# A change to a kernel

A Trainium2 kernel in raw Bass. Each change is traced through the code before it is run; then its result is given, and at the end why.

## The inputs

From the reference program:

~~~python
D_MODEL = 1024
BATCH = 1
SEQ = 1024
DEPTH = 1
RWKV_HEAD = 64
D_RWKV = D_MODEL // 2
N_RWKV_HEADS = D_RWKV // RWKV_HEAD
DECAY_LORA = 64
AAA_LORA = 64
GATE_LORA = 160
LN_X_EPS = 64e-5
D_CONV = D_MODEL // 2
CONV_WIDTH = 3
N_MEM = 256
N_XHEADS = 4
XHEAD_DIM = D_MODEL // N_XHEADS
D_FF = 4 * D_MODEL
RMS_EPS = 1e-6
SPLITS = (D_RWKV, D_RWKV, D_RWKV, DECAY_LORA, AAA_LORA, GATE_LORA,
          D_CONV, D_CONV, D_CONV,
          D_MODEL, D_MODEL)
D_IN = sum(SPLITS)
RWKV_COLS = 3 * D_RWKV + DECAY_LORA + AAA_LORA + GATE_LORA
CHUNK = 64
SB_BLOCK = 128
EPS = 1e-6
DN_HEADS = 4
DN_DK = 128
DN_DV = 128
DN_CONV = 4
SB_HEADS = 8
SB_DH = 64
DN_WIDTH = DN_HEADS * DN_DV
SB_WIDTH = SB_HEADS * SB_DH
N_BRANCH = 2
A_QKV1 = 2 * DN_HEADS * DN_DK + DN_WIDTH
A_Z1 = A_QKV1 + DN_WIDTH
A_B1 = A_Z1 + DN_HEADS
A_A1 = A_B1 + DN_HEADS
B_QKV1 = A_A1 + 3 * SB_WIDTH
B_Z1 = B_QKV1 + SB_WIDTH
G1 = B_Z1 + N_BRANCH * D_MODEL
PROJ_WIDTH = G1
_drawn_inputs = setup_inputs
def setup_inputs(seed=0):
    out = dict(first_inputs(seed))
    for name, value in second_inputs(seed + 1).items():
        if name != "x":
            out[name + "_2"] = value
    return out
def setup_inputs(seed=0):
    import zlib
    import numpy as np
    out = dict(_drawn_inputs(seed))
    spreads = {}
    factors = {'b_gate': 8.0,
     'w_lora_w': 8.0,
     'a0': 5.452,
     'k_k': 3.851,
     'k_a': 3.616,
     'ln_x_w': 3.795,
     'ln_x_b': 8.0,
     'norm_xattn': 8.0,
     'norm_mem': 6.83,
     'norm_gain_2': 4.627,
     'b_gate_2': 8.0,
     'dn_out_gain_2': 8.0,
     'sb_q_gain_2': 8.0,
     'sb_k_gain_2': 8.0}
    for name, (base, spread) in spreads.items():
        noise = np.random.default_rng([zlib.crc32(name.encode()), seed]).standard_normal(out[name].shape)
        drawn = base * np.exp(spread * noise) if base else spread * noise
        out[name] = __import__('jax').numpy.asarray(drawn.astype(out[name].dtype))
    for name, factor in factors.items():
        out[name] = (out[name] * factor).astype(out[name].dtype)
    return out
~~~

## The kernel

This version passes the check below. Parts that the changes do not touch are left out, as marked.

~~~python
from contextlib import ExitStack
import concourse.bass as bass
from concourse import mybir
F32 = mybir.dt.float32
F32R = mybir.dt.float32r
ALU = mybir.AluOpType
ACT = mybir.ActivationFunctionType
AX_X = mybir.AxisListType.X
P = 128
SEQ = 1024
HALF = 512
D = 1024
KT = D // P
N_MEM = 256
# ... lines 15 to 29 left out
def wait(eng, sem, value):
    if not (isinstance(value, int) and value <= 0):
        eng.wait_ge(sem, value)
# ... lines 33 to 41 left out
    def wait(self, eng, value=None):
        wait(eng, self.sem, self.total + self.shift if value is None else value)
# ... lines 44 to 60 left out
    def __init__(self, core, sources, turns, shift=0):
        self.core, self.sources, self.turns, self.shift = core, sources, turns, shift
# ... lines 63 to 154 left out
    def split(self, pool, beside=None):
# ... lines 156 to 200 left out
class LateNorm:
# ... lines 202 to 207 left out
    def begin(self):
        self.rounded, self.split, self.squared, self.added = (self.c.sem(f"{self.name}_{n}")
                                                              for n in ("rounded", "split", "squared", "added"))
        self.totalled, self.summed, self.made = (self.c.sem(f"{self.name}_{n}") for n in ("totalled", "summed", "made"))
    def round(self, act, k):
        c = self.c
        act.activation(self.dst[0][:, k], c.x[:, k], ACT.Copy, scale=self.gain(k)).then_inc(self.rounded, 1)
# ... lines 215 to 221 left out
    def dve_rest(self, dve, k):
        c = self.c
        hi, lo = self.dst
        dve.wait_ge(self.rounded, k + 1)
# ... lines 226 to 297 left out
    c.ident = sb("ident", [P, P])
# ... lines 299 to 311 left out
    c.ps = ctx.enter_context(nc.psum_tensor("ps", [P, 8, HALF], F32))
# ... lines 313 to 398 left out
    turned, copied = c.sem("out_turned"), c.sem("out_copied")
# ... lines 400 to 422 left out
def mlp(c):
# ... lines 424 to 429 left out
    taken, squared, rounded = c.sem("hid_taken"), c.sem("hid_squared"), c.sem("hid_rounded")
# ... lines 431 to 437 left out
    def build(norm, late):
# ... lines 439 to 444 left out
        with nc.Block() as block:
# ... lines 446 to 480 left out
            def _(act):
                for g, (w_up, w_down) in enumerate(streams):
                    def turn(i):
                        for u in range(2):
                            k = bass.ds(i * 2 + u, 1)
                            n = (g * pairs + i) * 4 + 2 * u
                            for h in range(2):
                                act.wait_ge(squared, n + (h + 1))
                                act.copy(hid_hi[:, k, h * HALF:(h + 1) * HALF].rearrange("p a n -> p (a n)"),
                                         relu[:, h]).then_inc(rounded, 1)
# ... lines 491 to 496 left out
            def _(dve):
# ... lines 498 to 500 left out
                for g, (w_up, w_down) in enumerate(streams):
                    def up_turn(i):
                        for u in range(2):
# ... lines 504 to 514 left out
                            for h in range(2):
                                dve.wait_ge(rounded, n + (h + 1))
# ... lines 517 to 545 left out
HEAD = 64
# ... lines 547 to 549 left out
TILES = SEQ // P
# ... lines 551 to 568 left out
def rwkv_features(c):
# ... lines 570 to 593 left out
    copied, mixed, cleared = c.sem("rw_copied"), c.sem("rw_mixed"), c.sem("rw_cleared")
# ... lines 595 to 606 left out
    def build(following, tail):
        weights.begin()
        with nc.Block() as block:
# ... lines 610 to 642 left out
            def _(pe):
# ... lines 644 to 661 left out
                def key_totals(i):
                    pe.wait_ge(squared, i + 1)
                    pe.wait_ge(lora_taken, 6 * i + 6)
                    for t in range(TILES):
                        last = pe.matmul(c.ps[:, 6, 2 * t:2 * t + 2], sq[:, t * P:(t + 1) * P], sides, start=True, stop=True,
                                         skip_group_check=True)
                    last.then_inc(totalled, 1)
                def key_factors(i):
                    pe.wait_ge(inverted, 2 * i + 2)
                    for t in range(TILES):
                        for g in range(2):
                            one = factor[:, 2 * t + g:2 * t + g + 1].broadcast_to([P, HEAD])
# ... lines 674 to 696 left out
            def _(act):
# ... lines 698 to 705 left out
                def decay_and_rate(i, h):
# ... lines 707 to 709 left out
                    act.activation(log_w[:, cut], c.ps[:, 6], ACT.Sigmoid, bias=vec(c, "w0", i)).then_inc(lora_taken, 1)
                    act.activation(a_gate[:, cut], c.ps[:, 7], ACT.Sigmoid, bias=vec(c, "a0", i)).then_inc(lora_taken, 1)
                def copy(i, n):
                    weights.done(act, i, n)
                    if n:
                        wait(act, stored[("r_t", "v_t")[n - 1]], 16 * i)
                    act.copy(plain[n][:, 0:1], c.eps[:, 3:4]).then_inc(copied, 1)
                    act.activation(plain[n][:, 1:SEQ + 1], both(2 * n), ACT.Copy,
                                   scale=vec(c, "mu_shift", i + order[n])).then_inc(copied, 1)
                stage(0)
                tail.act_copy(act, plain[2], vec(c, "mu_shift", 14))
                for i in range(CT):
# ... lines 722 to 735 left out
                    act.activation(factor[:], c.ps[:, 6, 0:2 * TILES], ACT.Sqrt, bias=c.eps[:, 3:4]).then_inc(rooted, 1)
                    act.wait_ge(decayed, i + 1)
                    act.activation(l_prev[:], l_prev[:], ACT.Exp, scale=DECAY).then_inc(exps, 1)
                    act.activation(e_neg[:], l_b[:], ACT.Exp, scale=-DECAY).then_inc(negated, 1)
                    act.wait_ge(negated, i + 1)
                    act.activation(l_b[:], l_b[:], ACT.Exp, scale=DECAY).then_inc(exps, 1)
# ... lines 742 to 837 left out
        self.ident, self.upper, self.upper_eq = (tile[:, PER_BLOCK + n] for n in range(3))
# ... lines 839 to 862 left out
        cut = slice(h * P, (h + 1) * P)
        last = pe.matmul(banks[0][:, cut], n_t[:, h], t[:, h], start=True, stop=True)
# ... lines 865 to 868 left out
        cut = slice(h * P, (h + 1) * P)
        if n < LEVELS - 1:
            pe.matmul(banks[1][:, cut], t_t[:, h], x[:, h], start=True, stop=True)
        last = pe.matmul(banks[2][:, cut], x[:, h], t_t[:, h], start=True, stop=True)
# ... lines 873 to 881 left out
    for bank, buf, which in ((banks[1], t, 0), (banks[2], t_t, 1)):
# ... lines 883 to 912 left out
    def wait(self, eng, i):
        eng.wait_ge(self.loaded[i % 2], 64 * (i // 2 + 1))
def rwkv_scan(c, following, first_in):
    nc = c.nc
    ps = c.ps
# ... lines 918 to 929 left out
    both, columns_first = [P, 2, CT, BLOCK], [P, CT, 2, BLOCK]
    a_r, k_in, b_in = first_in.a_r, first_in.k, first_in.b
# ... lines 932 to 951 left out
    products, masked, copied, filled = (c.sem(f"scan_{n}") for n in ("products", "masked", "copied", "filled"))
# ... lines 953 to 963 left out
    def copy(eng, name, i):
        if i >= 0:
            eng.wait_ge(copied, act_count[name, i])
# ... lines 967 to 977 left out
    with nc.Block() as block:
# ... lines 979 to 1013 left out
        def _(pool):
# ... lines 1015 to 1030 left out
            def ident_into(dst):
                one = c.ones[:, 0:BLOCK].unsqueeze(1).broadcast_to([P, 2 * CT, BLOCK])
                pool.tensor_tensor(dst[:].rearrange("p b c n -> p (b c) n"), m.ident.unsqueeze(1).broadcast_to([P, 2 * CT, BLOCK]),
                                   one, ALU.mult).then_inc(filled, 1)
# ... lines 1035 to 1059 left out
        def _(pe):
# ... lines 1061 to 1072 left out
            def scores(i):
                first_in.wait(pe, i)
                for turned_side in range(2):
                    for ct in range(CT):
                        for g, b in ((0, 0), (1, 1), (1, 0), (0, 1)):
                            a, bb = a_r[rows[g], i % 3, ct, 0, rows[b]], b_in[rows[g], i % 2, ct, rows[b]]
                            lhs, rhs = (bb, a) if turned_side else (a, bb)
                            last = pe.matmul(ps[rows[b], 6 - g, (far_column if turned_side else column)(ct)], lhs, rhs, start=True,
                                             stop=True, skip_group_check=True)
                last.then_inc(products, 1)
            def x_products(i):
                q = i % 2
                for ct in range(CT):
                    for c_, b in ((0, 0), (1, 1), (1, 0), (0, 1)):
                        last = pe.matmul(ps[rows[c_], b, column(ct)], ab[rows[b], c_, ct], t[q][rows[b], ct, c_], start=True, stop=True,
                                         skip_group_check=True)
# ... lines 1089 to 1104 left out
            def from_state(i, b):
                q, a = i % 2, i % 3
                for ct in range(CT):
                    cut = column(ct)
                    for g in range(2):
                        pe.matmul(ps[rows[1 - g], 3, cut], a_r[rows[g], a, ct, 0, rows[b]], state[rows[g], ct], start=ct == 0, stop=False,
                                  skip_group_check=True)
                    for g in range(2):
                        pe.matmul(ps[rows[g], 4, cut], state[rows[g], ct], a_r[rows[g], a, ct, 1, rows[b]], start=ct == 0, stop=False,
                                  skip_group_check=True)
                    for g in range(2):
                        pe.matmul(ps[rows[1 - g], 3, cut], ar[q][rows[g], b, ct, 0], nat["v"][q][rows[g], b, ct], start=False, stop=True,
                                  skip_group_check=True)
                    for g in range(2):
                        last = pe.matmul(ps[rows[g], 4, cut], nat["v"][q][rows[g], b, ct], ar[q][rows[g], b, ct, 1], start=False, stop=False,
                                         skip_group_check=True)
                last.then_inc(products, 1)
            def solved(i, b):
# ... lines 1123 to 1128 left out
                for ct in range(CT):
                    for g in range(2):
                        own = rows[1 - g]
                        last = pe.matmul(ps[own, 4, far_column(ct)], t_t[q][own, b, ct], u[own, ct], start=False, stop=True,
                                         skip_group_check=True)
                last.then_inc(products, 1)
            def to_state(i, b):
                q = i % 2
                copy(pe, f"sa{b}", i)
                for ct in range(CT):
                    for g in range(2):
                        own = rows[1 - g]
                        pe.matmul(ps[rows[g], 3, far_column(ct)], nat["b"][q][own, b, ct], sa[own, ct], start=False, stop=True,
                                  skip_group_check=True)
                for ct in range(CT):
                    for g in range(2):
                        own = rows[1 - g]
                        last = pe.matmul(ps[rows[g], 4, column(ct)], sa[own, ct], rb[q][own, b, ct], start=False, stop=True,
                                         skip_group_check=True)
# ... lines 1148 to 1343 left out
BRANCH = KT * SEQ * 4
def place(buf, i, h):
    return buf[:, bass.ds(i, 1), h * HALF:(h + 1) * HALF].rearrange("p a n -> p (a n)")
class RwkvOutput:
    def __init__(self, c):
# ... lines 1349 to 1353 left out
        self.summed, self.made, self.rounded, self.split = (c.sem(f"ro_{n}") for n in ("summed", "made", "rounded", "split"))
# ... lines 1355 to 1359 left out
        cut = slice(h * HALF, (h + 1) * HALF)
# ... lines 1361 to 1364 left out
        cut = slice(h * HALF, (h + 1) * HALF)
# ... lines 1366 to 1379 left out
    def act_after(self, act, i, h):
        act.wait_ge(self.summed, i * 4 + (2 * h + 2))
        wait(act, self.made, i * 2 + h)
        act.activation(self.root[:], self.c.ps[:, 5], ACT.Sqrt, bias=self.c.eps[:, 1:2], scale=1.0 / HEAD).then_inc(self.rooted, 1)
    def act_late(self, act, i, h):
        act.wait_ge(self.made, i * 2 + (h + 1))
        apart(self.c, act)
        act.copy(place(self.c.br_hi, i, h), self.dev[:]).then_inc(self.rounded, 1)
    def dve(self, dve, i, h):
# ... lines 1389 to 1405 left out
        dve.wait_ge(self.rounded, i * 2 + (h + 1))
        dve.tensor_tensor(place(c.br_lo, i, h), dev, place(c.br_hi, i, h).bitcast(F32), ALU.subtract).then_inc(self.split, 1)
class DeltaOutput:
    def __init__(self, c):
# ... lines 1410 to 1413 left out
        self.loaded, self.made, self.rounded, self.split = (c.sem(f"do_{n}") for n in ("loaded", "made", "rounded", "split"))
# ... lines 1415 to 1418 left out
        cut = slice(h * HALF, (h + 1) * HALF)
# ... lines 1420 to 1433 left out
    def act_after(self, act, i, h):
        act.wait_ge(self.summed, i * 2 + (h + 1))
        act.activation(self.root[:], self.c.ps[:, 4], ACT.Sqrt, bias=self.c.eps[:, 0:1], scale=1.0 / P).then_inc(self.rooted, 1)
    def act_late(self, act, i, h):
        act.wait_ge(self.made, i * 2 + (h + 1))
        apart(self.c, act)
        act.copy(place(self.c.br_hi, i, h), self.o[:]).then_inc(self.rounded, 1)
    def dve(self, dve, i, h):
# ... lines 1442 to 1449 left out
        dve.wait_ge(self.rounded, i * 2 + (h + 1))
        dve.tensor_tensor(place(c.br_lo, i, h), o, place(c.br_hi, i, h).bitcast(F32), ALU.subtract).then_inc(self.split, 1)
class ShortConv:
    def __init__(self, c, side, following):
# ... lines 1454 to 1459 left out
        self.copied, self.product, self.ended, self.made, self.rounded, self.split = (
            c.sem(f"conv_{n}") for n in ("copied", "product", "ended", "made", "rounded", "split"))
# ... lines 1462 to 1484 left out
    def act(self, act):
        c = self.c
        act.wait_ge(self.side.split, 2 * CT)
        def turn(i):
# ... lines 1489 to 1492 left out
            for h in range(2):
                act.wait_ge(self.made, i * 2 + (h + 1))
                apart(c, act)
                act.copy(place(c.br_hi, i + CT, h), self.y[h][:]).then_inc(self.rounded, 1)
        rolled(act, CT, turn)
    def dve(self, dve):
        c, v = self.c, self.c.v_steps
        def turn(i):
# ... lines 1501 to 1521 left out
            for h in range(2):
                dve.wait_ge(self.rounded, i * 2 + (h + 1))
                dve.tensor_tensor(place(c.br_lo, i + CT, h), self.y[h][:], place(c.br_hi, i + CT, h).bitcast(F32),
                                  ALU.subtract).then_inc(self.split, 1)
        rolled(dve, CT, turn, v)
def gates(c, name, w_in, first_column, bias):
# ... lines 1528 to 1532 left out
    def build(side, sig, after=None, late=None, following=lambda sp, weights: None):
# ... lines 1534 to 1543 left out
        with nc.Block() as block:
# ... lines 1545 to 1618 left out
            def _(act):
                def turn(i):
                    for u in range(per):
# ... lines 1622 to 1632 left out
                        act.activation(sig[u % len(sig)],
                                       fresh[:] if late else c.ps[:, 2 * (u % 2):2 * (u % 2) + 2].rearrange("p b n -> p (b n)"),
                                       ACT.Sigmoid, bias=vec(c, bias, i * 2 + (u // 2 + (u % 2) * KT))).then_inc(gated, 1)
# ... lines 1636 to 1661 left out
def merge(c, name, w_a, w_b):
    nc = c.nc
    top, low = w_a.rearrange("(k p) n -> p k n", p=P), w_b.rearrange("(k p) n -> p k n", p=P)
    weights = Weights(c, [lambda i, u=u: tuple(w[:, :, bass.ds(i * (2 * P) + u * P, P)] for w in (top, low)) for u in range(2)],
# ... lines 1666 to 1670 left out
    def build(following):
# ... lines 1672 to 1677 left out
        rounded, split = ([c.sem(f"{name}_{n}{h}") for h in range(2)] for n in ("rounded", "split"))
        with nc.Block() as block:
# ... lines 1680 to 1707 left out
            def _(pe):
                def turn(i):
                    for u in range(2):
# ... lines 1711 to 1716 left out
                        weights.multiply(pe, u, [c.ps[:, b], c.ps[:, b + 1]], c.br_hi, c.br_lo, kts=range(KT // 2))
                        weights.multiply(pe, u, [c.ps[:, b + 2], c.ps[:, b + 3]], c.br_hi, c.br_lo,
# ... lines 1719 to 1727 left out
            def _(act):
                def turn(i):
                    for u in range(2):
                        for h in range(2):
                            act.wait_ge(made[h], i * 2 + (u + 1))
                            apart(c, act)
                            act.copy(place(c.h_hi, i * 2 + u, h), gates[u][0][:, h]).then_inc(rounded[h], 1)
# ... lines 1735 to 1738 left out
            def _(dve):
                def turn(i):
                    for u in range(2):
# ... lines 1742 to 1749 left out
                        for h in range(2):
                            dve.wait_ge(rounded[h], i * 2 + (u + 1))
# ... lines 1752 to 1804 left out
class Start:
    FIRST = 2
    def __init__(self, c):
# ... lines 1808 to 1810 left out
        self.mem_hi = at(c, 0, "mem_hi", [P, KT, N_MEM], F32R)
        self.mem_lo = at(c, 8192, "mem_lo", [P, KT, N_MEM], F32R)
        self.mem_t = at_h(c, 32768, "mem_t", [P, KT, N_MEM])
        self.junk = [at_h(c, 4096 * (1 + n), f"squares{n}", [P, D]) for n in range(2)]
        self.sums = at(c, 65536 + 4 * PER_BLOCK * P + 4 * N_MASKS * BLOCK, "square_sums", [P, 2 + TILES])
        self.vectors = Vectors(c)
        self.x_in = [c.sem(f"x_loaded{t}") for t in range(len(self.tiles))]
        self.turned, self.copied, self.squared = c.sem("tile_turned"), c.sem("tile_copied"), c.sem("tile_squared")
# ... lines 1819 to 1829 left out
    def pool(self, pool):
# ... lines 1831 to 1839 left out
        for buf, value in ((c.ident, 0.0), (c.ones, 1.0), (c.ones_64, 1.0), (c.upper, 1.0),
# ... lines 1841 to 1845 left out
        pool.affine_select(out=c.ident[:], in_=c.ident[:], compare_op=ALU.not_equal, fill=1.0, base=0,
# ... lines 1847 to 1856 left out
    def turn(self, pe, t):
# ... lines 1858 to 1860 left out
        for k in range(KT):
            last = pe.transpose(c.ps[:, 2 * (t % 2) + k // 4, (k % 4) * P:(k % 4 + 1) * P], self.xin[:, t, k * P:(k + 1) * P],
                                c.ident[:])
        last.then_inc(self.turned, 1)
    def pe(self, pe):
# ... lines 1866 to 1871 left out
        for s in range(2):
            last = pe.transpose(c.ps[:, 4, s * P:(s + 1) * P], self.vectors.rows[:, s, :], c.ident[:])
# ... lines 1874 to 1876 left out
    def square(self, act, t):
        act.wait_ge(self.x_in[t], 16)
        wait(act, self.squared, t - 1)
        act.activation(self.junk[t % 2][:], self.xin[:, t], ACT.Square, accum_out=self.sums[:, t:t + 1]).then_inc(self.squared, 1)
# ... lines 1881 to 1892 left out
    def copy(self, dve, t):
        c = self.c
        dve.wait_ge(self.turned, t + 1)
        dst = c.x[:, :, (t - 2) * P:(t - 1) * P] if t > 1 else self.mem_t[:, :, t * P:(t + 1) * P]
        dve.tensor_copy(dst, c.ps[:, 2 * (t % 2):2 * (t % 2) + 2, :].rearrange("p b (k n) -> p (b k) n", n=P)).then_inc(self.copied, 1)
# ... lines 1898 to 1910 left out
class MemoryKeys:
    TILES = 16
    RAW = 4
    def __init__(self, c, start):
# ... lines 1915 to 1919 left out
        self.keys = at_h(c, 32768 + 20480, "mem_keys", [P, KT, N_MEM])
        self.values = at(c, 0, "mem_values", [P, 2, D])
        scratch(c, "mem_k", [KT, P, N_MEM])
        scratch(c, "mem_v", [2, P, D])
        self.loaded = [c.sem(f"kv_loaded{s}") for s in range(self.RAW)]
        self.rounded, self.split, self.done = c.sem("kv_rounded"), c.sem("kv_split"), c.sem("kv_done")
# ... lines 1926 to 1939 left out
    def round(self, act, j):
        act.wait_ge(self.loaded[j % self.RAW], 16 * (j // self.RAW + 1))
        wait(act, self.done, j - 2)
        act.copy(self.hi[j % 3][:], self.raw[j % self.RAW][:]).then_inc(self.rounded, 1)
    def subtract(self, dve, j):
        dve.wait_ge(self.rounded, j + 1)
# ... lines 1946 to 1962 left out
    def turn_keys(self, pe):
        c = self.c
        pe.wait_ge(self.keys_taken, 4)
        for k in range(KT):
            for m in range(2):
                last = pe.transpose(c.ps[:, k // 2, (2 * (k % 2) + m) * P:(2 * (k % 2) + m + 1) * P],
                                    self.plain_keys[:, m, k * P:(k + 1) * P], c.ident[:])
# ... lines 1970 to 1974 left out
class MixNorm:
    def __init__(self, c, start):
# ... lines 1977 to 1981 left out
        self.scaled, self.rounded, self.split = (c.sem(f"mix_{n}") for n in ("scaled", "rounded", "split"))
    def root(self, act):
# ... lines 1984 to 1986 left out
        act.activation(start.sums[:], start.sums[:], ACT.Sqrt, bias=self.c.eps[:, 0:1], scale=1.0 / D).then_inc(self.rooted, 1)
    def factors(self, dve):
        c, sums = self.c, self.start.sums
        dve.wait_ge(self.rooted, 1)
        dve.reciprocal(sums[:], sums[:]).then_inc(self.made, 1)
        dve.wait_ge(self.made, 1)
        dve.tensor_tensor(self.diag[:], c.ident[:].unsqueeze(1).broadcast_to([P, TILES, P]),
                          sums[:, 2:].unsqueeze(2).broadcast_to([P, TILES, P]), ALU.mult).then_inc(self.made, 1)
# ... lines 1995 to 2014 left out
    def round(self, act, k):
        act.wait_ge(self.scaled, k + 1)
        act.copy(self.c.h_hi[:, k], self.whole[k % 2][:]).then_inc(self.rounded, 1)
    def subtract(self, dve, k):
        c = self.c
        dve.wait_ge(self.rounded, k + 1)
        dve.tensor_tensor(c.h_lo[:, k], self.whole[k % 2][:], c.h_hi[:, k].bitcast(F32), ALU.subtract).then_inc(self.split, 1)
def start_to_loras(c):
# ... lines 2023 to 2026 left out
    factor = start.sums
# ... lines 2028 to 2039 left out
    cleared, copied, moved = c.sem("lora_cleared"), c.sem("lora_copied"), c.sem("lora_mixed_done")
# ... lines 2041 to 2043 left out
    lora_tail.copied, lora_tail.mixed, lora_tail.made = (c.sem(f"lora_tail_{n}") for n in ("copied", "mixed", "made"))
# ... lines 2045 to 2173 left out
def load_head(c, sp, hd):
    s = hd % 2
    sp.dma_start(c.xa_k[:, s], c.scratch["mem_k"][2 * hd:2 * hd + 2].rearrange("k p n -> p k n")).then_inc(c.xa_loaded[s], 16)
    sp.dma_start(c.xa_v[:, s], c.scratch["mem_v"][:, :, hd * XD:(hd + 1) * XD].rearrange("m p n -> p m n")).then_inc(
        c.xa_loaded[s], 16)
def queries(c):
# ... lines 2180 to 2182 left out
    c.xa_k, c.xa_v = at_h(c, BRANCH, "xa_k", [P, 2, 2, N_MEM]), at_h(c, BRANCH + 4096, "xa_v", [P, 2, 2, XD])
    c.xa_loaded = [c.sem("xa_loaded0"), c.sem("xa_loaded1")]
    copied = [c.sem("q_copied0"), c.sem("q_copied1")]
    def build(norm):
        with nc.Block() as block:
            @block.sync
            def _(sp):
                weights.load_rest(sp)
                for hd in range(2):
                    load_head(c, sp, hd)
            @block.gpsimd
            def _(pool):
                weights.split(pool)
            @block.tensor
            def _(pe):
                def turn(i):
                    for u in range(2):
                        weights.ready(pe, i, u)
                        wait(pe, copied[u], i)
                        if not weights.skip(i, u):
                            weights.multiply(pe, u, [c.ps[:, 2 * u], c.ps[:, 2 * u + 1]], c.br_hi, c.br_lo).then_inc(c.tile_done, 1)
                rolled(pe, KT // 2, turn)
            @block.vector
            def _(dve):
                norm.dve_factor(dve)
                def turn(i):
                    for u in range(2):
                        weights.done(dve, i, u)
                        apart(c, dve)
                        dve.scalar_tensor_tensor(out=c.q[:, bass.ds(i * 2 + u, 1)].rearrange("p a n -> p (a n)"),
                                                 in0=c.ps[:, 2 * u:2 * u + 2].rearrange("p b n -> p (b n)"), scalar=XD ** -0.5,
                                                 in1=norm.factor[:], op0=ALU.mult, op1=ALU.mult).then_inc(copied[u], 1)
                rolled(dve, KT // 2, turn)
    return weights, build
def attention(c, following):
    nc = c.nc
    k_in, v_in, loaded = c.xa_k, c.xa_v, c.xa_loaded
    prob = at_h(c, BRANCH + 8192, "xa_prob", [P, 4, N_MEM])
    p_t = at_h(c, BRANCH + 12288, "xa_prob_t", [P, 2, 2, HALF])
    top, neg, total = (at_h(c, BRANCH + 20480 + 32 * n, f"xa_{name}", [P, 4]) for n, name in enumerate(("top", "neg", "total")))
    scored, turned, summed = c.sem("xa_scored"), c.sem("xa_turned"), c.sem("xa_summed")
# ... lines 2224 to 2229 stand in the diff
        @block.sync
        def _(sp):
            following.load_first(sp)
            for hd in range(2, N_XHEADS):
                sp.wait_ge(summed, 2 * (hd - 1))
                load_head(c, sp, hd)
        @block.gpsimd
        def _(pool):
            following.split_first(pool)
        @block.tensor
        def _(pe):
            def score(n):
                hd, t = divmod(n, TILES)
# ... lines 2243 to 2258 stand in the diff
                score(n)
            for n in range(n_steps):
                if n + 3 < n_steps:
                    score(n + 3)
# ... lines 2263 to 2269 stand in the diff
            def before(k):
                if k == KT - 2:
                    sum_values(quads - 1)
                pe.wait_ge(split, 4 * (k // 2) + (2 if k % 2 else 1))
                pe.wait_ge(split, 4 * (k // 2) + (4 if k % 2 else 3))
            pe.wait_ge(exps, n_steps)
            following.multiply_early(pe, [([ps[:, 0], ps[:, 1]], range(KT))], c.br_hi, c.br_lo, before)
        @block.scalar
        def _(act):
            def exp(n):
# ... lines 2280 to 2292 stand in the diff
                    exp(n + 1)
# ... lines 2294 to 2302 stand in the diff
            v = c.v_steps
# ... lines 2304 to 2310 stand in the diff
            def take_rest(g):
                hd, h = divmod(g, 2)
# ... lines 2313 to 2319 stand in the diff
            for n in range(n_steps):
                if n + 2 < n_steps:
                    peak(n + 2)
                one = slice(n % 4, n % 4 + 1)
                dve.wait_ge(exps, n + 1)
# ... lines 2325 to 2332 stand in the diff
BETA_COLUMN = 4 * D_RWKV
SB_COLUMN = BETA_COLUMN + 2 * DN_HEADS
GATE_COLUMN_2 = SB_COLUMN + 4 * D_RWKV
DN_AHEAD = 36928
class DeltaInputs:
    def __init__(self, c):
        self.c = c
        c.delta_inputs = self
        base = DN_AHEAD
        def buf(name, shape):
            nonlocal base
            b = at(c, base, f"dn_{name}", shape)
            n = 4
            for m in shape[1:]:
                n *= m
            base += n
            return b
        self.tile = {n: [buf(f"{n}0", [P, DN_HEADS, 2 * P])] for n in "kqv"}
        self.left, self.grown = (buf(n, [P, DN_HEADS, 2 * P]) for n in ("left", "grown"))
        self.spare, self.spare_end = base, max(base, 59104)
        base = self.spare_end
        self.a = buf("a", [P, 2, 2, DN_HEADS, BLOCK])
        self.up_h = buf("up_h", [P, 2, 4, BLOCK])
        self.masks = Masks(buf("masks", [P, N_MASKS, BLOCK]))
        self.tile["k"].append(buf("k1", [P, DN_HEADS, 2 * P]))
        assert c.aux_base + 32 + base <= 229376, base
        base = DN_AHEAD - 8192
        for n in "qv":
            self.tile[n].append(buf(f"{n}1", [P, DN_HEADS, 2 * P]))
        self.loaded = {n: [c.sem(f"dn_{n}_loaded{q}") for q in range(2)] for n in "kqv"}
# ... lines 2363 to 2399 left out
def second_projections(c, late):
# ... lines 2401 to 2425 left out
    copied, sigmoid, squared, summed, rooted = (c.sem(f"p2_{n}") for n in ("copied", "sigmoid", "squared", "summed", "rooted"))
# ... lines 2427 to 2456 left out
    with nc.Block() as block:
# ... lines 2458 to 2529 left out
        def _(pe):
# ... lines 2531 to 2545 left out
            def turn_rows():
                eye = c.ident[0:n_rows, 0:n_rows]
# ... lines 2548 to 2552 left out
                for b, src in enumerate((cum, beta)):
                    for t in range(CHUNKS):
                        for hp in range(2):
                            n = b * CHUNKS + t
                            last = pe.matmul(c.ps[BLOCK * hp:BLOCK * (hp + 1), 7, n * n_rows:(n + 1) * n_rows],
                                             src[:, t * BLOCK:(t + 1) * BLOCK], eye, start=True, stop=True, skip_group_check=True)
                last.then_inc(turned, 1)
            def sums(n, i):
                ones = c.ones if n in CONV else c.ones_64
                pe.wait_ge(squared, nth(NORM, n, i))
                wait(pe, rooted, nth(NORM, n, i) - 1)
                for h in range(2):
                    last = pe.matmul(c.ps[:, 4 + h], ones[:], sq[:, h * HALF:(h + 1) * HALF], start=True, stop=True)
                last.then_inc(summed, 1)
            for i in range(CT):
                amid = {2: ("sq", 1), 3: ("sk", 5), 4: ("q", 2), 6: ("k", 5)} if first(i) else \
                    {1: ("sq", 4), 3: ("sk", 5), 4: ("q", 2), 6: ("k", 5)}
                for u, n in enumerate(kinds):
# ... lines 2571 to 2574 left out
                    def between(k):
                        if k == at_k:
                            sums(m, i)
# ... lines 2578 to 2587 left out
        def _(act):
            act.wait_ge(few_loaded, 48)
            act.copy(few_hi[:], few[:]).then_inc(few_split, 1)
            act.activation(params[:, 2:3], params[:, 1:2], ACT.Exp).then_inc(rows_made, 1)
            act.wait_ge(totals, 1)
            act.activation(late.factor[:], c.ps[:, 6:8].rearrange("p b n -> p (b n)"), ACT.Sqrt, bias=c.eps[:, 5:6],
                           scale=1.0 / D).then_inc(factor_made, 1)
            act.activation(late.root[:], c.ps[:, 4:6].rearrange("p b n -> p (b n)"), ACT.Sqrt, bias=c.eps[:, 0:1],
# ... lines 2596 to 2599 left out
            def soft_rows():
# ... lines 2601 to 2603 left out
                act.activation(soft[:], soft[:], ACT.Exp, scale=-1.0).then_inc(rows_made, 1)
                act.wait_ge(rows_made, 6)
                act.activation(soft[:], soft[:], ACT.Ln, bias=c.eps[0:n_rows, 2:3]).then_inc(rows_made, 1)
            def grow_rows():
                act.wait_ge(rows_made, 11)
                act.activation(soft[:], cum[:], ACT.Exp).then_inc(rows_made, 1)
                act.activation(keep[:], keep[:], ACT.Exp).then_inc(rows_made, 1)
            def take_columns():
# ... lines 2612 to 2621 left out
                act.activation(steps[:], cols[:, TILES:2 * TILES, DN_HEADS:n_rows], ACT.Exp).then_inc(cols_made, 1)
            def root_of(m, i):
                act.wait_ge(summed, nth(NORM, m, i))
                wait(act, normed, nth(NORM, m, i) - 1)
                act.activation(root[:], c.ps[:, 4:6].rearrange("p b n -> p (b n)"), ACT.Sqrt,
                               bias=c.eps[:, 4:5] if m == "sq" else c.eps[:, 0:1],
# ... lines 2628 to 2818 left out
def delta_rule(c, following):
    nc = c.nc
    ps = c.ps
    inputs = c.delta_inputs
    k_in, q_in, v_in = (inputs.tile[n] for n in "kqv")
# ... lines 2824 to 2843 left out
    both, columns_first = [P, 2, CT, BLOCK], [P, CT, 2, BLOCK]
# ... lines 2845 to 2867 left out
    products, masked, copied, filled = (c.sem(f"dn_{n}") for n in ("products", "masked", "copied", "filled"))
# ... lines 2869 to 2884 left out
    def copy(eng, name, j):
        if j >= 0:
            eng.wait_ge(copied, act_count[name, j])
# ... lines 2888 to 2900 left out
    with nc.Block() as block:
# ... lines 2902 to 2941 left out
        def _(pool):
# ... lines 2943 to 2954 left out
            def beside_left(j, r):
                out_ = k_left[:, r].rearrange("p b a two n -> p (a two) b n")
                pool.tensor_tensor(out_, k_in[j % 2][:, :, r * P:(r + 1) * P].rearrange("p h (b n) -> p h b n", b=2),
                                   left[:, :, r * P:(r + 1) * P].rearrange("p h (b n) -> p h b n", b=2), ALU.mult).then_inc(filled, 1)
            for turn in range(-1, TURNS + 2):
# ... lines 2960 to 2989 left out
                if in_turn(after):
                    product(pool, "tr5", after - 2)
                    pool.tensor_tensor(t[after % 2][:].rearrange("p c b n -> p (c b) n"),
                                       m.ident.unsqueeze(1).broadcast_to([P, 2 * CT, BLOCK]),
# ... lines 2994 to 2998 left out
                if in_turn(j):
                    product(pool, "r3", j - 2)
                    pool.wait_ge(rows_in["grown"], 16 * (j + 1))
                    for r in range(2):
                        cut = slice(r * P, (r + 1) * P)
                        pool.tensor_tensor(k_grown[j % 2][:, :, cut], k_in[j % 2][:, :, cut], grown[:, :, cut], ALU.mult).then_inc(filled, 1)
        @block.tensor
        def _(pe):
            def scores(j):
                inputs.wait_keys(pe, j)
                for r in range(2):
                    for h in range(DN_HEADS):
                        for b in range(2):
                            k = k_in[j % 2][:, h, column(2 * r + b)]
                            last = pe.matmul(ps[rows[b], 6, column(r * DN_HEADS + h)], k, k, start=True, stop=True,
                                             skip_group_check=True)
                last.then_inc(products, 1)
            def queries(j):
                pe.wait_ge(loaded["q"][j % 2], 16 * (j // 2 + 1))
                for a in range(2):
                    for n in range(4):
                        for hp in range(2):
                            h = 2 * a + hp
                            last = pe.matmul(ps[rows[hp], 7, column(a * 4 + n)], k_in[j % 2][:, h, column(n)],
                                             q_in[j % 2][:, h, column(n)], start=True, stop=True, skip_group_check=True)
                last.then_inc(products, 1)
            def x_products(j):
                q = j % 2
                for ct in range(CT):
                    for c_, b in ((0, 0), (1, 1), (1, 0), (0, 1)):
                        last = pe.matmul(ps[rows[c_], b, column(ct)], ab[rows[b], ct // 2, 2 * (ct % 2) + c_], t[q][rows[b], ct, c_], start=True, stop=True,
                                         skip_group_check=True)
                last.then_inc(products, 1)
            def t_products(j):
                q = j % 2
                for ct in range(CT):
                    for c_, b in ((0, 0), (1, 1), (1, 0), (0, 1)):
                        last = pe.matmul(ps[rows[b], c_, column(CT + ct)], t_t[q][rows[c_], b, ct], x[rows[c_], b, ct], start=True,
                                         stop=True, skip_group_check=True)
                last.then_inc(products, 1)
            def turn_t(j, bank):
                for ct in range(CT):
                    last = pe.transpose(ps[:, bank, ct * P:(ct + 1) * P], t[j % 2][:, ct], c.ident[:])
                last.then_inc(products, 1)
            def natural(j, r):
                fill(pe, f"kd{r}", j)
                for b in range(2):
                    for a in range(2):
                        k = 2 * b + a
                        last = pe.transpose(ps[:, 6, k * P:(k + 1) * P], k_left[:, r, b, a].rearrange("p two n -> p (two n)"), c.ident[:])
                last.then_inc(products, 1)
            def values(j, n):
                if n == 0:
                    pe.wait_ge(loaded["v"][j % 2], 16 * (j // 2 + 1))
                for a in range(2):
                    for hp in range(2):
                        pe.matmul(ps[rows[hp], 3, a * P:(a + 1) * P], v_in[j % 2][:, 2 * a + hp, column(n)], neg_ident[:],
                                  start=a == 0, stop=False, skip_group_check=True)
            def from_state(j, n):
                mask(pe, f"st{step_before(j, n)[1]}", step_before(j, n)[0])
                for a in range(2):
                    for hp in range(2):
                        last = pe.matmul(ps[rows[hp], 3, a * P:(a + 1) * P], k_grown[j % 2][:, 2 * a + hp, column(n)], state[:, hp, a],
                                         start=False, stop=True, skip_group_check=True)
                last.then_inc(products, 1)
                copy(pe, f"o{step_before(j, n)[1]}", step_before(j, n)[0])
                for a in range(2):
                    for hp in range(2):
                        pe.matmul(ps[:, 4 + hp, column(CT + a)], state[:, hp, a], q_in[j % 2][:, 2 * a + hp, column(n)],
                                  start=a == 0, stop=False, skip_group_check=True)
# ... lines 3069 to 3183 left out
        def _(act):
            act.activation(neg_ident[:], c.ident[:], ACT.Copy, scale=-1.0).then_inc(cleared, 1)
            def turned(j, bank):
                act.copy(t_t[j % 2][:], ps[:, bank].rearrange("p (c b n) -> p b c n", b=2, n=BLOCK)).then_inc(copied, 1)
            def take_rest(j, n):
                product(act, f"r{n}", j)
                for a in range(2):
                    chunk = 4 * j + n
                    last = act.activation(rest[:, a], ps[:, 3, a * P:(a + 1) * P], ACT.Copy, scale=c.half_beta[:, chunk, a:a + 1])
                last.then_inc(copied, 1)
# ... lines 3194 to 3206 left out
            for turn in range(-1, TURNS + 2):
# ... lines 3208 to 3221 left out
                if now:
# ... lines 3223 to 3225 left out
                    act.activation(up_h[:], up_h[:], ACT.Exp).then_inc(copied, 1)
# ... lines 3227 to 3238 left out
                if in_turn(after):
                    mask(act, "uam", after)
                    act.activation(up_a, up_a, ACT.Exp).then_inc(copied, 1)
# ... lines 3242 to 3259 left out
        def _(dve):
# ... lines 3261 to 3266 left out
            def scores(bank):
                return ps[:, bank].rearrange("p (r h n) -> p r h n", r=2, n=BLOCK)
# ... lines 3269 to 3284 left out
            for turn in range(-1, TURNS + 2):
# ... lines 3286 to 3311 left out
                if now:
# ... lines 3313 to 3315 left out
                    dve.tensor_tensor(q_k[j % 2][:].rearrange("p a r b n -> p a (r b) n"), scores(7), up_h[:], ALU.mult).then_inc(masked, 1)
                    mask_x(j, 5)
                if in_turn(after):
                    product(dve, "kk", after)
                    dve.tensor_tensor(held[:], scores(6), own(c.step_col, after), ALU.mult).then_inc(masked, 1)
# ... lines 3321 to 3351 left out
def stick_breaking(c, following, inputs):
# ... lines 3353 to 3369 left out
    q_in, k_in, v_in = ([tile[n] for tile in inputs.tile] for n in "qkv")
# ... lines 3371 to 3380 left out
    turned, copied, summed = (c.sem(f"sb_{n}") for n in ("turned", "copied", "summed"))
    values_turned, natural = c.sem("sb_values_turned"), c.sem("sb_natural")
    gates_in, taken, rounded, split = ([c.sem(f"sb_{n}{h}") for h in range(2)] for n in ("gates_in", "taken", "rounded", "split"))
    z_src = c.scratch["second_zb"]
    ps = c.ps
    with nc.Block() as block:
# ... lines 3387 to 3414 left out
        def _(pe):
# ... lines 3416 to 3424 left out
            def score(n):
# ... lines 3426 to 3428 left out
                for hd in heads:
                    rows = slice(SB_HEAD * hd, SB_HEAD * (hd + 1))
                    last = pe.matmul(ps[:, 2 * (n % 2) + hd, 0:width], q_in[ct % 2][rows, qb * P:(qb + 1) * P],
                                     k_in[ct % 2][rows, kh * HALF:kh * HALF + width], start=True, stop=not diagonal,
                                     skip_group_check=True)
                for hd in heads if diagonal else ():
                    last = pe.matmul(ps[:, 2 * (n % 2) + hd, width - P:width], c.ident[:], forbid[:], start=False, stop=True,
                                     skip_group_check=True)
# ... lines 3437 to 3482 left out
        def _(act):
# ... lines 3484 to 3493 left out
            def round_sums(ct, h):
                act.wait_ge(taken[h], ct + 1)
                act.copy(c.br_hi[:, ct + CT, h * HALF:(h + 1) * HALF], o_b[:, h]).then_inc(rounded[h], 1)
# ... lines 3497 to 3511 left out
        def _(dve):
# ... lines 3513 to 3518 left out
            def take_rest(ct, h):
                cut = slice(h * HALF, (h + 1) * HALF)
                dve.wait_ge(rounded[h], ct + 1)
                dve.tensor_tensor(c.br_lo[:, ct + CT, cut], o_b[:, h], c.br_hi[:, ct + CT, cut].bitcast(F32),
                                  ALU.subtract).then_inc(split[h], 1)
# ... lines 3524 to 3558 left out
    c.br_hi = at(c, 0, "branch_2_hi", [P, KT, SEQ], F32R)
    c.br_lo = at(c, BRANCH, "branch_2_lo", [P, KT, SEQ], F32R)
# ... lines 3561 to 3577 left out
    c.br_hi = at(c, 0, "branch_hi", [P, KT, SEQ], F32R)
    c.br_lo = at(c, BRANCH, "branch_lo", [P, KT, SEQ], F32R)
# ... lines 3580 to 3582 left out
    gate(side, sig, after=ShortConv(c, side, merge_weights))
# ... lines 3584 to 3617 left out
~~~

## The check

Each version is built for the chip and then run in the instruction-level simulator with its race detector on. The run must end, and the outputs must be finite and agree with the reference within bounds. A version can fail by a data race, a semaphore race, a deadlock, NaN or inf, wrong values, a read of memory that it has not written, or a refusal by the build. The simulator fills memory that was never written with NaN and refuses most reads of bytes that still belong to an earlier tile.

## Change 1, to the kernel above

~~~diff
--- before.py
+++ after.py
@@ -2224,6 +2224,12 @@
     exps, copied, rounded = c.sem("xa_exps"), c.sem("xa_copied"), c.sem("xa_rounded")
     tops, normed, split = c.sem("xa_tops"), c.sem("xa_normed"), c.sem("xa_split")
     ps = c.ps
+    def scores(n):
+        return ps[:, n % 4 // 2, (n % 2) * N_MEM:(n % 2 + 1) * N_MEM]
+    def turned_at(n, m):
+        return ps[:, 2, (n % 2) * N_MEM + m * P:(n % 2) * N_MEM + (m + 1) * P]
+    def sums(g, e):
+        return ps[:, 4 + 2 * (g % 2) + e]
     n_steps = N_XHEADS * TILES
     quads = n_steps // 4
     with nc.Block() as block:
@@ -2243,16 +2249,16 @@
                 pe.wait_ge(loaded[hd % 2], (hd // 2 + 1) * 32)
                 wait(pe, exps, n - 3)
                 for k in range(2):
-                    last = pe.matmul(ps[:, n % 4, 0:N_MEM], c.q[:, 2 * hd + k, t * P:(t + 1) * P], k_in[:, hd % 2, k],
-                                     start=k == 0, stop=k == 1)
+                    last = pe.matmul(scores(n), c.q[:, 2 * hd + k, t * P:(t + 1) * P], k_in[:, hd % 2, k],
+                                     start=k == 0, stop=k == 1, skip_group_check=True)
                 last.then_inc(scored, 1)
             def sum_values(g):
                 hd = g // 2
                 pe.wait_ge(copied, 4 * g + 4)
-                wait(pe, split, 2 * g)
+                wait(pe, split, 2 * (g - 1))
                 for e in range(2):
                     for m in range(2):
-                        last = pe.matmul(ps[:, 6 + e], v_in[:, hd % 2, m, e * P:(e + 1) * P], p_t[:, g % 2, m],
+                        last = pe.matmul(sums(g, e), v_in[:, hd % 2, m, e * P:(e + 1) * P], p_t[:, g % 2, m],
                                          start=m == 0, stop=m == 1)
                 last.then_inc(summed, 1)
             for n in range(3):
@@ -2263,7 +2269,7 @@
                 pe.wait_ge(normed, n + 1)
                 wait(pe, copied, n - 1)
                 for m in range(2):
-                    last = pe.transpose(ps[:, 4 + n % 2, m * P:(m + 1) * P], prob[:, n % 4, m * P:(m + 1) * P], c.ident[:])
+                    last = pe.transpose(turned_at(n, m), prob[:, n % 4, m * P:(m + 1) * P], c.ident[:])
                 last.then_inc(turned, 1)
                 if n % 4 == 1 and n > 4:
                     sum_values(n // 4 - 1)
@@ -2280,13 +2286,13 @@
                 act.wait_ge(tops, 2 * n + 2)
                 wait(act, turned, n - 3)
                 one = slice(n % 4, n % 4 + 1)
-                act.activation(prob[:, n % 4], ps[:, n % 4, 0:N_MEM], ACT.Exp, bias=neg[:, one],
+                act.activation(prob[:, n % 4], scores(n), ACT.Exp, bias=neg[:, one],
                                accum_out=total[:, one]).then_inc(exps, 1)
             def round_sums(g):
                 hd, h = divmod(g, 2)
                 act.wait_ge(summed, g + 1)
                 for e in range(2):
-                    act.copy(c.br_hi[:, 2 * hd + e, h * HALF:(h + 1) * HALF], ps[:, 6 + e]).then_inc(rounded, 1)
+                    act.copy(c.br_hi[:, 2 * hd + e, h * HALF:(h + 1) * HALF], sums(g, e)).then_inc(rounded, 1)
             exp(0)
             for n in range(n_steps):
                 if n + 1 < n_steps:
@@ -2294,9 +2300,10 @@
                 act.wait_ge(turned, n + 1)
                 wait(act, summed, n // 4 - 1)
                 act.copy(p_t[:, n // 4 % 2, :, (n % 4) * P:(n % 4 + 1) * P],
-                         ps[:, 4 + n % 2, 0:2 * P].rearrange("p (m n) -> p m n", n=P)).then_inc(copied, 1)
-                if n % 4 == 2 and n > 4:
-                    round_sums(n // 4 - 1)
+                         ps[:, 2, (n % 2) * N_MEM:(n % 2 + 1) * N_MEM].rearrange("p (m n) -> p m n", n=P)).then_inc(copied, 1)
+                if n % 4 == 1 and n > 8:
+                    round_sums(n // 4 - 2)
+            round_sums(quads - 2)
             round_sums(quads - 1)
         @block.vector
         def _(dve):
@@ -2304,7 +2311,7 @@
             def peak(n):
                 one = slice(n % 4, n % 4 + 1)
                 dve.wait_ge(scored, n + 1)
-                dve.tensor_reduce(top[:, one], ps[:, n % 4, 0:N_MEM], AX_X, ALU.max).then_inc(tops, 1)
+                dve.tensor_reduce(top[:, one], scores(n), AX_X, ALU.max).then_inc(tops, 1)
                 dve.wait_ge(tops, 2 * n + 1)
                 wait(dve, exps, n - 3)
                 dve.tensor_scalar(neg[:, one], top[:, one], -1.0, None, ALU.mult).then_inc(tops, 1)
@@ -2313,7 +2320,7 @@
                 for e in range(2):
                     cut = slice(h * HALF, (h + 1) * HALF)
                     dve.wait_ge(rounded, 2 * g + e + 1)
-                    dve.tensor_tensor(c.br_lo[:, 2 * hd + e, cut], ps[:, 6 + e], c.br_hi[:, 2 * hd + e, cut].bitcast(F32),
+                    dve.tensor_tensor(c.br_lo[:, 2 * hd + e, cut], sums(g, e), c.br_hi[:, 2 * hd + e, cut].bitcast(F32),
                                       ALU.subtract).then_inc(split, 1)
             peak(0)
             peak(1)
@@ -2325,8 +2332,9 @@
                 v.mark(dve.reciprocal(total[:, one], total[:, one]))
                 v.wait(dve)
                 dve.tensor_scalar(prob[:, n % 4], prob[:, n % 4], total[:, one], None, ALU.mult).then_inc(normed, 1)
-                if n % 4 == 3 and n > 4:
-                    take_rest(n // 4 - 1)
+                if n % 4 == 1 and n > 8:
+                    take_rest(n // 4 - 2)
+            take_rest(quads - 2)
             take_rest(quads - 1)
 DN_HEADS = 4
 SB_HEAD = 64
~~~

### Trace

1. Hunks in order.
 - New helpers. `scores(n)` puts score n in bank `n % 4 // 2` (bank 0 or 1), columns 0–255 for even n and 256–511 for odd n. `turned_at(n, m)` is bank 2, half `n % 2`. `sums(g, e)` is bank `4 + 2 * (g % 2) + e`.
 - `score` writes `scores(n)` with `skip_group_check=True`. `sum_values` waits `split` at `2 * (g - 1)` and writes `sums(g, e)`.
 - The transpose writes `turned_at(n, m)`.
 - `exp` reads `scores(n)`. `round_sums` reads `sums(g, e)`.
 - The copy into `p_t` reads bank 2. `round_sums(n // 4 - 2)` runs at n % 4 == 1, n > 8, with two at the end.
 - `peak` reads `scores(n)`. `take_rest` reads `sums(g, e)`.
 - `take_rest` is moved in the same way.

2. Sizes. TILES = 8 and N_XHEADS = 4, so n_steps = 32 and quads = 8. N_MEM = 256 fp32 is 1024 bytes, so two scores fill one 2 KiB bank exactly. In bank 2, `turned_at(1, 1)` ends at column 256 + 256 = 512. `sums` reaches bank 7. No index is out of range.

3. Do two accumulation groups in one bank destroy each other? `score(0)` runs k=0 with start, then k=1 with stop; only then does `score(1)` start in columns 256–511. The Trainium skill's PSUM page says `first_mm` clears bits, not data, over the bank. TensorE matmuls complete in program order, so the first group is finished by then and nothing later accumulates onto it. The sums are therefore intact, and the transposes do not accumulate either.

4. Are byte-level reuses ordered? `score(n+3)` waits `exps` >= n, so `exp(n-1)`, the last reader of that slot, is done, and its peak came before through `tops`. Transpose n waits `copied` >= n - 1, so the copy of n-2 (same half) is done. Same bytes are ordered throughout.

5. Is the new `sums` double buffer ordered? Group g reuses the banks of g-2. `split` gains 2 per group, so after `take_rest(g-2)` it is 2(g-1), which is exactly the new wait. For g = 2: wait 2. For g = 7: wait 12, met by `take_rest(5)`. `take_rest` itself waits `rounded` at `2 * g + e + 1`, so the ACT copy has ended as well. This reuse is closed.

6. Can the later placement deadlock? PE issues `sum_values(0)` at n=5, `sum_values(1)` at n=9, and `sum_values(2)` at n=13 (split >= 2). DVE runs `take_rest(0)` at n=9, after raising `normed` to 10; it waits `rounded` 1 and 2. ACT at n=9 does `exp(10)` (tops 22, from `peak(10)` issued at DVE n=8), then waits `turned` 10, which needs `normed` 10, already raised. Then `round_sums(0)` needs `summed` 1, from PE n=5. All are met.
 The end: n=29 gives `round_sums(5)` and `take_rest(5)`, then 6 and 7 follow. `sum_values(6)` at PE n=29 needs split 10 from `take_rest(4)` at n=25. At k=6, `before` calls `sum_values(7)` with wait 12; k=4 and k=5 wait at most 12 before that. k=6 then waits 13 and 15, which groups 6 and 7 supply. There is no cycle.

7. Are the `p_t` slots safe? The ACT copy at n=8 waits `summed` 1, at n=12 waits 2, unchanged. Slot g%2 is rewritten only after `sum_values(g-2)`. That holds.

8. Bank sharing between engines. Before, each score had its own bank of four, and the two transpose outputs had banks 4 and 5. Now neighbours share one. The PSUM page states that two engines on one bank and quadrant at once collide, even at disjoint columns and even read against read, and that guarding must go by bank. Does anything order `peak(0)` against `score(1)`?
 PE prologue: `score(0)`, `score(1)`, `score(2)` run back to back; `wait(pe, exps, n - 3)` is a wait on -3, -2, -1, which the helper skips. `score(0)` writes bank 0 columns 0–255 and raises `scored` to 1. DVE `peak(0)` waits `scored` >= 1 and then reads bank 0. At that time PE is on `score(1)`, which writes bank 0 columns 256–511 on all 128 partitions. `score(1)` has no wait on `tops`, and `peak(0)` does not wait for `scored` 2. Nothing orders the two, and the natural timing overlaps them: a TensorE write with a VectorE read of the same bank and quadrants.

9. A middle trip, n=8. PE at n=8 issues `score(11)` into bank 11 % 4 // 2 = 1, waiting only `exps` >= 8. `scores(10)` sits in bank 1 too, and `peak(10)` waits only `scored` >= 11, which `score(10)` gives. So the pair is unordered again. Likewise ACT `exp(n)` for even n waits `tops` 2n + 2, while DVE moves on to `peak(n+1)` in the same bank: ScalarE and VectorE reads meet with no edge.

10. Bank 2. Transpose n waits `normed` n+1 and `copied` n-1, so the ACT copy of n-1 may still read bank 2 while PE writes the other half. For n=1 the wait is `copied` >= 0, so none. This is a third unordered pair by bank.

11. Late hand-over: `following.multiply_early` writes banks 0 and 1 after `exps` >= 32; every score reader is done then. `sum_values(7)` writes banks 6 and 7, clear of it.

12. Weighing. The values, the counts and the slot waits are all sound, so deadlock and wrong values by reuse are unlikely. What remains is bank sharing: `score(1)` against `peak(0)` in bank 0 is met first and lies on the ordinary schedule, with bank 2 and the exp/peak pairs behind it. The byte ranges are disjoint, so only a check by bank sees it; the stated check counts bank conflicts. The forecast is a PSUM bank conflict between TensorE and VectorE in bank 0 at the start of the attention.

Verdict before the run: it fails with a data race (chance of passing: 20 in 100).

### Result

The version failed with a data race.

~~~text
PsumBankConflict: PSUM bank conflict (core 0): DVE READ(ps) and the earlier PE WRITE(ps) both use PSUM bank 0, partitions 0-31, and nothing orders them: the earlier instruction is PE instruction #6770 and engine DVE is only synchronized with PE instructions through #6768.
Prior Instruction I-9608 :  PE Matmult out=[dt.float32@ps_set+256:[[4096, 128], [1, 256]]] in=[dt.float32@xa_k_8873_set+256:[[1024, 128], [1, 256]], dt.float32@queries_8872_set+1152:[[8192, 128], [1, 128]]] start_tensor_calc=False stop_tensor_calc=True tile_size=(128, 128) tile_position=(0, 0)  update:S[xa_scored]++1
Current Instruction I-10174 : DVE TensorReduce wait:S[xa_scored]>=1 out=[dt.float32@xa_top_9575_set:[[4, 128], [1, 1]]] in=[dt.float32@ps_set:[[4096, 128], [1, 256]]] op=AluOpType.max axis=AxisListType.X  update:S[xa_tops]++1
~~~

## Trying a fix

Step 8 found it: PE #6770 is the closing matmul of `score(1)`, bank 0 from column 256, against `peak(0)`, synchronized through #6768 by `xa_scored` >= 1. Steps 9 and 10 are the same slip. Banks 0 to 3 can alternate two each; bank reuse then needs `exps` >= n - 1.

~~~diff
--- before.py
+++ after.py
@@ -2226,7 +2226,7 @@
     ps = c.ps
     def scores(n):
-        return ps[:, n % 4 // 2, (n % 2) * N_MEM:(n % 2 + 1) * N_MEM]
+        return ps[:, n % 2, 0:N_MEM]
     def turned_at(n, m):
-        return ps[:, 2, (n % 2) * N_MEM + m * P:(n % 2) * N_MEM + (m + 1) * P]
+        return ps[:, 2 + n % 2, m * P:(m + 1) * P]
     def sums(g, e):
         return ps[:, 4 + 2 * (g % 2) + e]
@@ -2248,8 +2248,8 @@
                 hd, t = divmod(n, TILES)
                 pe.wait_ge(loaded[hd % 2], (hd // 2 + 1) * 32)
-                wait(pe, exps, n - 3)
+                wait(pe, exps, n - 1)
                 for k in range(2):
                     last = pe.matmul(scores(n), c.q[:, 2 * hd + k, t * P:(t + 1) * P], k_in[:, hd % 2, k],
-                                     start=k == 0, stop=k == 1, skip_group_check=True)
+                                     start=k == 0, stop=k == 1)
                 last.then_inc(scored, 1)
             def sum_values(g):
@@ -2301,5 +2301,5 @@
                 wait(act, summed, n // 4 - 1)
                 act.copy(p_t[:, n // 4 % 2, :, (n % 4) * P:(n % 4 + 1) * P],
-                         ps[:, 2, (n % 2) * N_MEM:(n % 2 + 1) * N_MEM].rearrange("p (m n) -> p m n", n=P)).then_inc(copied, 1)
+                         ps[:, 2 + n % 2, 0:2 * P].rearrange("p (m n) -> p m n", n=P)).then_inc(copied, 1)
                 if n % 4 == 1 and n > 8:
                     round_sums(n // 4 - 2)
~~~

`exps` >= n - 1 means `exp(n-2)`, and through `tops` its peak, has left the bank before `score(n)` writes it. `copied` >= n - 1 does the same for the transposes. The new risk is a deadlock: in trip n, `score(n+3)` needs `exp(n+1)`, which ACT issues before waiting for transpose n, and `peak(n+1)` belongs to the previous DVE trip, so no cycle appears. The sums keep their four banks and waits. A pass is likely. Chance of passing: 90 in 100.

The patched version passed the check.

The run confirms that the patched version has no reported conflict or deadlock; it was not run on a chip. The patch cures the fault and keeps four banks for the sums. It gives up the packing, so bank 3 is no longer free, and lookahead: `score(n + 3)` now waits for `exp(n + 1)`, not `exp(n - 1)`. Three score banks and one transpose bank under `copied` >= n are an alternative, not run. No hunk was tested alone.

## Why change 1 failed

The rule is on the Trainium skill's PSUM page: two engines must be kept apart by bank and 32-partition quadrant, disjoint columns included. Before the change each live score had a bank of its own and transposes alternated between two, so the waits that guarded the bytes guarded the banks too.

A run on a chip would go wrong whenever the accesses overlap: the page reports `PSUM_COLLISION` and mostly wrong data for the reader.

The trace in hindsight. The forecast was right, and step 8 decided it. One clause of step 12 is not supported: the check as stated lists a data race and does not name bank conflicts; that a bank conflict counts as one is shown by the result.

Steps 3, 5 and 11 hold. The further pairs of steps 9 and 10 follow from the printed code but were not reported. The patched version has none of them: score n waits until `exp(n - 2)` has left its bank, and transposes n and n-1 lie in different banks. The failing run stopped at the first peak and did not test the deadlock reasoning of step 6. The patched run ended with the same late `round_sums` and `take_rest`, under a stricter score wait.

To carry over. When a change packs tiles of several in-flight steps into one PSUM bank, recheck every pair of engines by bank and 32-partition quadrant: semaphores that order equal bytes need not order neighbours in the bank.
